# A change to a kernel

A Trainium2 kernel in raw Bass. Each change is traced through the code before it is run; then its result is given, and at the end why.

## The inputs

From the reference program:

~~~python
D_MODEL = 1024
BATCH = 1
SEQ = 1024
DEPTH = 2
DEC_BATCH = 8
DEC_SEQ = 16
PAST_LEN = 2048
CHUNK = 64
N_MIXERS = 2
N_CONV_LAYERS = (DEPTH + 1) // 2
N_HGRN_LAYERS = DEPTH // 2
CONV_K = 31
HG_HEADS = 8
HG_DK = D_MODEL // HG_HEADS
HG_DV = D_MODEL // HG_HEADS
HG_BLOCK = 16
D_FF = 2816
FFN_K = 3
EPS = 1e-6
kernel_name = 'hybrid_conformer_hgrn2_stream_step'
_drawn_inputs = setup_inputs
def setup_inputs(seed: int = 0) -> dict:
    key = jax.random.key(seed)
    ks = iter(jax.random.split(key, 32))
    def nrm(shape, scale):
        return jax.random.normal(next(ks), shape, jnp.float32) * scale
    D, F = D_MODEL, D_FF
    NC, NH = N_CONV_LAYERS, N_HGRN_LAYERS
    return {
        'x_prompt': nrm((BATCH, SEQ, D), 1.0),
        'x_sample': nrm((DEC_BATCH, DEC_SEQ, D), 1.0),
        'cache_conv': nrm((NC, DEC_BATCH, CONV_K - 1, D), 0.5),
        'state_hgrn': nrm((NH, DEC_BATCH, HG_HEADS, HG_DK, HG_DV), 0.5),
        'cache_ffn': nrm((DEPTH, DEC_BATCH, FFN_K - 1, 2 * F), 1.0),
        'norm_mix_w': 1.0 + nrm((DEPTH, D), 0.02),
        'norm_ffn_w': 1.0 + nrm((DEPTH, D), 0.02),
        'norm_final_w': 1.0 + nrm((D,), 0.02),
        'cv_w_pw1': nrm((NC, D, 2 * D), D ** -0.5),
        'cv_b_pw1': nrm((NC, 2 * D), 0.02),
        'cv_w_dw': nrm((NC, CONV_K, D), CONV_K ** -0.5),
        'cv_b_dw': nrm((NC, D), 0.02),
        'cv_ln_g': 1.0 + nrm((NC, D), 0.02),
        'cv_ln_b': nrm((NC, D), 0.02),
        'cv_w_pw2': nrm((NC, D, D), D ** -0.5),
        'cv_b_pw2': nrm((NC, D), 0.02),
        'hg_w_in': nrm((NH, D, 4 * D), D ** -0.5),
        'hg_lb_logits': nrm((NH, D), 0.5),
        'hg_norm_w': 1.0 + nrm((NH, D), 0.02),
        'hg_w_o': nrm((NH, D, D), D ** -0.5),
        'ff_w_up': nrm((DEPTH, D, 2 * F), D ** -0.5),
        'ff_b_up': nrm((DEPTH, 2 * F), 0.02),
        'ff_w_dw': nrm((DEPTH, FFN_K, 2 * F), FFN_K ** -0.5),
        'ff_b_dw': nrm((DEPTH, 2 * F), 0.02),
        'ff_w_down': nrm((DEPTH, F, D), F ** -0.5),
        'ff_b_down': nrm((DEPTH, D), 0.02),
    }
def setup_inputs(seed=0):
    import zlib
    import numpy as np
    out = dict(_drawn_inputs(seed))
    spreads = {}
    factors = {'norm_final_w': 8.2,
     'cv_ln_g': 2.974,
     'cv_ln_b': 3.327,
     'hg_norm_w': 22.359,
     'cv_b_pw2': 2.715,
     'ff_b_dw': 3.55,
     'ff_b_down': 2.781}
    for name, (base, spread) in spreads.items():
        noise = np.random.default_rng([zlib.crc32(name.encode()), seed]).standard_normal(out[name].shape)
        drawn = base * np.exp(spread * noise) if base else spread * noise
        out[name] = __import__('jax').numpy.asarray(drawn.astype(out[name].dtype))
    for name, factor in factors.items():
        out[name] = (out[name] * factor).astype(out[name].dtype)
    return out
~~~

## The kernel

This version passes the check below. Parts that the changes do not touch are left out, as marked.

~~~python
from contextlib import ExitStack
import concourse.bass as bass
from concourse import mybir
ALU = mybir.AluOpType
ACT = mybir.ActivationFunctionType
F32 = mybir.dt.float32
F32R = mybir.dt.float32r
U8 = mybir.dt.uint8
P = 128
D = 1024
SEQ = 1024
NB, NS = 8, 16
T = SEQ + NB * NS
KD = D // P
# ... lines 15 to 20 left out
FT = FF // P
FGROUPS = FT // 2
HEADS = 8
EPS = 1e-6
NCH = 3
COLS = SEQ // BLK + NB
BANK_GROUPS = 12
CW = T // NCH
# ... lines 29 to 31 left out
HALF, SUB = T // 2, T // 4
PAIRS = KD // 2
PRODUCTS = 7
RING = 6
RING_AT = (4, 1, 3, 5, 0, 2)
# ... lines 37 to 42 left out
U_PW2 = U_PW1 + 2 * KD
U_F0 = U_PW2 + KD
U_HG = U_F0 + FFN_UNITS
U_WO = U_HG + HG_BIGS
U_F1 = U_WO + KD
# ... lines 48 to 57 left out
T_F0 = T_PW2 + KD
T_HG = T_F0 + FFN_TILES
T_F1 = T_HG + KD
# ... lines 61 to 97 left out
def up_stored(layer, i, half):
    at = 0 if i == 0 and half == 0 else 6 * (i // 2) + (2 * (i % 2) + 1 if half else 2 if i % 2 else -2)
    return (D_F1 if layer else D_F0) + at
# ... lines 101 to 115 left out
class Count:
    def __init__(self, sem):
        self.sem, self.n, self.i, self.per = sem, 0, 0, 0
    def inc(self, ins):
        self.n += 1
        return ins.then_inc(self.sem, 1)
    def now(self):
        return self.n + self.i * self.per if self.per else self.n
    def enter(self, i, per):
        self.i, self.per, self.start = i, per, self.n
    def leave(self, times):
        assert self.n - self.start == self.per, (self.n - self.start, self.per)
        self.n = self.start + self.per * times
        self.i = self.per = 0
def build(nc, d_w, d_x, d_par, d_taps, d_ffp, d_fhist, d_chist, d_state, d_const, d_mask,
          o_y, o_convp, o_convs, o_hgp, o_hgs, o_ffn):
    with ExitStack() as ctx:
        def sb(name, shape, dt=F32):
            return ctx.enter_context(nc.sbuf_tensor(name, shape, dt))
        def sem(name):
            return ctx.enter_context(nc.semaphore(name))
        RSTD = sb("RSTD", [P, T])
        PAR = sb("PAR", [P, NPAR, KD])
        CONST = sb("CONST", [P, 2 * P + NB])
        IDENT = CONST[:, 0:P]
        ONES = CONST[:, P:2 * P]
        ROWM = CONST[:, 2 * P:2 * P + NB]
        NEG_MEAN = sb("NEG_MEAN", [P, P])[:]
        SMALL = sb("SMALL", [P, 3 + 2 * KD + TCH])
        EPSC = SMALL[:, 0:1]
# ... lines 146 to 150 left out
        ARENA_F = 17664
        XB_LOW = 6 * 4 * HALF + 2 * HALF
        def over(name, at, shape, dt=F32):
            with ExitStack() as here:
                if at:
                    here.enter_context(nc.sbuf_tensor(name + "_at", [P, at], F32))
                return here.enter_context(nc.sbuf_tensor(name, shape, dt))
        X_AT, XH_AT, W_AT = 0, KD * T, 3 * KD * T
        HGA_AT = W_AT + 6 * 1024
# ... lines 160 to 168 left out
        OPS = over("OPS", W_AT, [P, RING, 1024], F32R)
        RAW = [over("RAW0", XH_AT + RAW0_AT, [P, 2, 1024]), over("RAW1", X_AT + 4 * T, [P, 2, 1024])]
        U = over("U", XH_AT + U_AT, [P, 2, 2 + SEQ + NB * (2 + NS)])
        C = over("C", X_AT + KD * T - 2 * (SEQ + NB * (2 + NS)), [P, 2, SEQ + NB * (2 + NS)])
# ... lines 173 to 178 stand in the diff
        WRAW = sb("WRAW", [P, 2, 1024])
        WH = sb("WH", [P, 2, 1024], F32R)
        WL = sb("WL", [P, 2, 1024], F32R)
        HGA = sb("HGA", [P, ARENA_F])
        at = [0]
# ... lines 184 to 202 left out
        at[0] = squares_at
        CSQ = cut(3, T, of=HGA)
        CACC = WT_FLAT[:, 2 * BLK * SW:2 * BLK * SW + T]
        at[0] = 4 * T
# ... lines 207 to 213 left out
        at[0] = 3 * T
        DIAG = cut(T)
        at[0] = XB_LOW
        FFP = cut(2 * FT, 5)
        NEGB = cut(2 * FT)
        CB = cut(2 * FT)
        at[0] = 2 * (ARENA_F // 2) - 2 * T
        assert XB_LOW + 7 * 2 * FT <= at[0]
        FHIST = HGA[:, at[0]:at[0] + 4 * FT * NB].rearrange("p (a b) -> p a b", a=2 * FT)
        UOUT = HGA[:, at[0] + T:at[0] + T + 2 * FT * (2 + 2 * NB)].rearrange("p (a b) -> p a b", a=2 * FT)
        SQ_IN, ACC_IN = cut(1, T), cut(T)
        at[0] = 10 * T
        SQ = cut(2, T)
        ACC = cut(T)
        at[0] = 0
# ... lines 229 to 236 left out
        KT = cut(TCH, P, of=HGA)
        SC = cut(TCH, P, of=HGA)
        OSQ = cut(TCH, P, of=HGA)
        SIN = cut(NB, P, of=HGA)
# ... lines 241 to 246 stand in the diff
        IN_X = {(T4, 1): 0, (T1, 2): 1, (B22, 2): 2, (NT2, 2): 3}
        XL_AT = KD * T
        IN_XH = {(NT3, 2): (XL_AT, 1), (T4, 2): (XL_AT + T, 2), (B11, 2): (XL_AT + 2 * T, 3),
                 (B21, 2): (XL_AT + 3 * T, 4), (T1, 3): (FREE_AT, 4), (B11, 3): (XL_AT + 4 * T, 5),
# ... lines 251 to 266 left out
            return xb(s, p, True)[:, 1, :]
        def half(m, h):
            return X[:, m, h * HALF:(h + 1) * HALF]
# ... lines 270 to 276 stand in the diff
        OPENS = (0, 1, 3)
        def region(i, s):
# ... lines 279 to 292 stand in the diff
        def low_no(layer, s, p):
            return layer * len(LOWS) + LOWS.index((s, p)) + 1
        def sum_no(layer, s, p):
            return layer * len(SUMS) + SUMS.index((s, p)) + 1
        BANKS = ctx.enter_context(nc.psum_tensor("BANKS", [P, 8, 512], F32))
        PS, MB = BANKS[:, 0:2 * NCH, :], BANKS[:, 2 * NCH:8, :]
# ... lines 299 to 306 left out
        def big_place(what, h):
            p = 1 if (what, h) == ("Q", 0) else 0
            return PS[:, p * NCH:(p + 1) * NCH, 0:CW]
# ... lines 310 to 318 stand in the diff
        def part_chunks(l, part):
            if part == "A":
                return 0, A_CHUNKS
# ... lines 322 to 336 left out
        w_split = sem("w_split")
        ps_full = sem("ps_full")
        ps_free = [sem("ps_free0"), sem("ps_free1")]
        mb_full = sem("mb_full")
        mb_free = sem("mb_free")
# ... lines 342 to 364 left out
        sq_add = sem("sq_add")
# ... lines 366 to 373 left out
        var_full, root_rdy, spread_full = sem("var_full"), sem("root_rdy"), sem("spread_full")
# ... lines 375 to 381 left out
        g_rdy = sem("g_rdy")
        g_hi = sem("g_hi")
        g_lo = sem("g_lo")
# ... lines 385 to 390 stand in the diff
        res_kept = [sem(f"res_kept{p}") for p in range(PAIRS)]
        x_back = [sem(f"x_back{m}") for m in range(KD)]
        a_rdy, v_done = sem("a_rdy"), sem("v_done")
        hist_ld, g_kept, g_in = sem("hist_ld"), sem("g_kept"), sem("g_in")
# ... lines 395 to 410 left out
        def third(k):
            return slice(k * CW, (k + 1) * CW)
        def lin(i, per, c):
            return i * per + c if per else c
        def full(eng, n, i=0, per=0):
            eng.wait_ge(ps_full, lin(i, per, n + 1))
        def emptied(eng, n, i=0, per=0):
            eng.wait_ge(ps_free[n % 2], lin(i, per // 2, n // 2 + 1))
        def full_small(eng, what, h):
            eng.wait_ge(s_full, small_no(what, h) + 1)
        def emptied_small(eng, what, h):
            eng.wait_ge(s_free[small_place(what)], small_rank(what, h) + 1)
        def full_big(eng, what, h):
            eng.wait_ge(a_full, big_no(what, h) + 1)
        def emptied_big(eng, what, h):
            eng.wait_ge(a_free, big_no(what, h) + 1)
        def unit_tile(u):
# ... lines 428 to 431 left out
            if u < U_F0:
                return T_PW2 + u - U_PW2
            if u < U_HG:
                return ffn(u - U_F0, T_F0)
            if u < U_F1:
# ... lines 437 to 442 stand in the diff
                for t in range(2):
                    taps = bass.AP(WPD.tensor, (c * P + q * BLK) * WPAD + (1 - t) * BLK,
                                   [[1, BLK], [WPAD, BLK], [1, BLK]])
                    eng.dma_start(WT[own, :, t, own], taps).then_inc(wt_in, 16)
        block = ctx.enter_context(nc.Block())
        @block.sync
        def _(sp):
            def load(u, s):
                sp.dma_start(WRAW[:, s, :], d_w[u]).then_inc(raw_ld[s], 16)
            sp.dma_start(X[:, 0, :], d_x[0]).then_inc(x_in[0], 16)
            load(0, 0)
            for m in range(1, KD):
                sp.dma_start(X[:, m, :], d_x[m]).then_inc(x_in[m], 16)
                if m == 3:
# ... lines 457 to 471 stand in the diff
                def x_again(m):
                    sp.wait_ge(res_kept[m // 2], 32 * (layer + 1))
# ... lines 474 to 488 stand in the diff
                x_again(5)
                done(T1)
                x_again(6)
                done(NT3)
                down_load(1)
                x_again(7)
# ... lines 495 to 500 stand in the diff
            sp.wait_ge(wp_rdy, 1)
            sp.dma_start(WPD.rearrange("c p m -> p c m"), WP).then_inc(wp_out, 16)
            sp.wait_ge(wp_out, 16)
            sp.wait_ge(wt_zero, 1)
            blocks(sp, TOEPLITZ[0])
# ... lines 506 to 511 stand in the diff
                sp.wait_ge(w_split, u - 1)
                sp.dma_start(WRAW[:, u % 2, :], d_w[STORED[big]]).then_inc(raw_ld[u % 2], 16)
            for m in range(KD):
                u, cols = U_WO + m, slice(m * P, (m + 1) * P)
                sp.wait_ge(w_split, u - 1)
                of_heads = WRAW[:, u % 2, :].rearrange("p (h c) -> p h c", h=HEADS)
                sp.dma_start(of_heads[:, 0:HEADS - 1, :],
# ... lines 519 to 524 stand in the diff
                    sp.wait_ge(y_rdy, (KD - Y_POOL) * c + m - Y_POOL + 1)
                    sp.dma_start(o_y[m, :, third(c)], X[:, m, third(c)]).then_inc(outs, 16)
        @block.gpsimd
        def _(pool):
            def split(u, used=None):
# ... lines 530 to 541 left out
                nc.gpsimd.tensor_tensor(WL[:, s, :], WRAW[:, s, :], WH[:, s, :].bitcast(F32),
                                        ALU.subtract).then_inc(w_split, 1)
            def square(q0, m, sq=SQ, acc=ACC):
                pool.wait_ge(sq_rdy, q0 + m + 1)
                a = sq[:, m % sq.shape[1], :]
                if m == 0:
                    nc.gpsimd.tensor_copy(acc, a).then_inc(sq_add, 1)
                else:
# ... lines 550 to 556 stand in the diff
                    pool.wait_ge(op_lo, PRODUCTS * gi + 4)
                elif gi:
                    pool.wait_ge(op_lo, PRODUCTS * gi - 1)
# ... lines 560 to 583 stand in the diff
                up_low(i, layer, NT3, tmp(1))
                up_low(i, layer, B22, tmp(0))
# ... lines 586 to 594 stand in the diff
                pool.wait_ge(g_hi, layer * FGROUPS + 1)
                pool.wait_ge(up_done, PRODUCTS * (layer * FT + FT - 1) + NT2 + 1)
                nc.gpsimd.tensor_tensor(GHL[0][:, 1], GR[:], GHL[0][:, 0].bitcast(F32), ALU.subtract).then_inc(g_lo, 1)
                split(u0, used=(PRODUCTS * FT * (layer + 1) - 3, up_done))
# ... lines 599 to 604 stand in the diff
            split(1)
            pool.wait_ge(sq_add, Q_N0 + KD)
# ... lines 607 to 613 left out
            pool.wait_ge(mb_full, M_N0 + NCH)
# ... lines 615 to 617 left out
            for k in range(1, EARLY):
# ... lines 619 to 624 left out
                nc.gpsimd.tensor_tensor(MSUM, MSUM, X[:, k, :], ALU.add).then_inc(msum, 1)
# ... lines 626 to 628 left out
            for p in range(NCH * KD // 2):
                pool.wait_ge(ysq_rdy, 2 * p + 2)
                nc.gpsimd.tensor_tensor(LSQ[:, 2 * p, :], LSQ[:, 2 * p, :], LSQ[:, 2 * p + 1, :], ALU.add
                                        ).then_inc(pair_rdy, 1)
            for c in range(NCH):
# ... lines 634 to 641 stand in the diff
            for m in range(KD - 3):
                square(Q_HG, m)
            split(U_HG + 1)
            for m in range(KD - 3, KD):
# ... lines 646 to 653 stand in the diff
                square(Q_FIN, m)
            pool.wait_ge(x_scaled, Y_POOL)
# ... lines 656 to 661 left out
        def _(pe):
# ... lines 663 to 680 left out
            def big(n, u, i=0, per_n=0, per_u=0, lows=None, hand_over=False, between=None):
                pe.wait_ge(w_split, lin(i, per_u, u + 1))
# ... lines 683 to 688 left out
                product(n, parts, lows, hand_over, between).then_inc(ps_full, 1)
            def stats(m0, q0, acc=ACC):
                pe.wait_ge(sq_add, q0 + KD)
                for c in range(NCH):
                    if m0 + c >= 2:
                        pe.wait_ge(mb_free, m0 + c - 1)
                    nc.tensor.matmul(MB[:, (m0 + c) % 2, 0:CW], ONES, acc[:, third(c)],
                                     start=True, stop=True).then_inc(mb_full, 1)
            def ffn(layer, t0, u0, m0, q0, last=None):
                def product_part(i, s, pairs):
                    r = PRODUCTS * (layer * FT + i) + s
                    w, out = op(r), region(i, s)
                    for p in pairs:
# ... lines 702 to 704 left out
                        for q, (a, b) in enumerate(((0, 0), (0, 1), (1, 0))):
                            for c in range(2):
                                cols = slice(c * SUB, (c + 1) * SUB)
                                ins = nc.tensor.matmul(out[:, cols], w[:, a, p, :], x[:, b, cols],
                                                       start=s in OPENS and p == 0 and q == 0,
                                                       stop=p == PAIRS - 1 and q == 2, skip_group_check=True)
                    if p == PAIRS - 1:
# ... lines 712 to 718 stand in the diff
                        elif i == 1:
                            pe.wait_ge(mb_free, m0 + NCH)
                        else:
                            pe.wait_ge(read_v, 4 * (gi - 1))
                    elif s == B21:
                        if i == 0:
                            emptied(pe, t0 - 1)
                        else:
                            pe.wait_ge(read_v, 4 * (gi - 1) + 1)
                    elif s == NT2:
                        pe.wait_ge(read_a, 3 * gi + 1)
# ... lines 730 to 737 stand in the diff
                        pe.wait_ge(read_a, 3 * gi + 3)
                    else:
                        pe.wait_ge(read_v, 4 * gi + 2)
                every = range(PAIRS)
                for s in range(PRODUCTS):
                    ready(0, s)
                    product_part(0, s, every)
# ... lines 745 to 753 stand in the diff
                        product_part(i, s, every)
                pe.wait_ge(read_v, 4 * FT * (layer + 1) - 1)
                for j in range(FGROUPS):
                    pe.wait_ge(g_lo, layer * FGROUPS + j + 1)
                    for m in range(KD):
                        n, v = t0 + KD * j + m, u0 + 2 * j + m // 4
                        if m % 4 == 0:
                            pe.wait_ge(w_split, v + 1)
# ... lines 762 to 804 left out
            def first_unit():
# ... lines 806 to 811 left out
                for k in range(KD + 1):
# ... lines 813 to 815 left out
                    if k == 1:
                        pe.wait_ge(w_split, 1)
# ... lines 818 to 843 left out
                big(pw1_tile("V", c), U_PW1 + 2 * c + 1, between=with_conv(c - 1) if c - 1 in TOEPLITZ else None)
# ... lines 845 to 947 left out
                            ins = nc.tensor.matmul(big_place("V", 0)[:, c, :], w, x[:, k, third(c)],
                                                   start=(k == 0 and q == 0), stop=(k == KD - 1 and q == 2))
# ... lines 950 to 1021 left out
                    nc.tensor.matmul(chunk("O", c), VT[:, c, :], SC[:, c, :], start=True, stop=c in (0, PCH))
                    if 0 < c < PCH:
                        nc.tensor.matmul(chunk("O", c), ST[:, c - 1, :], q[:, c * P:(c + 1) * P],
                                         start=False, stop=True)
                for b in range(NB):
                    a = PCH * P + b * NS
                    ins = nc.tensor.matmul(chunk("O", PCH)[:, b * NS:(b + 1) * NS], SIN[:, b, :],
                                           q[:, a:a + NS], start=False, stop=True, skip_group_check=True)
                ins.then_inc(s_full, 1)
            def sums(h):
# ... lines 1032 to 1229 left out
        def _(act):
# ... lines 1231 to 1351 left out
            for c in range(NCH):
                for k in range(KD):
                    act.wait_ge(yn_rdy, KD * c + k + 1)
                    x = X[:, k, third(c)]
                    A(x, x, ACT.Silu, bias=PAR[:, C_LNB, k:k + 1], scale=PAR[:, C_LNG, k:k + 1]).then_inc(ln_out, 1)
# ... lines 1357 to 1364 left out
            def ffn(layer, t0, m0, q0, gain, late):
                def keep(m):
                    act.dma_start(XKEPT[m], X[:, m, :]).then_inc(res_kept[m // 2], 16)
                def square(m):
                    if m:
                        act.wait_ge(sq_add, q0 + m)
                    A(SQ_IN[:, 0, :], X[:, m, :], ACT.Square).then_inc(sq_rdy, 1)
                def freed(s, p):
                    if (s, p) == (B22, 2):
                        act.wait_ge(xb_lo, low_no(layer, T4, 1))
                        act.wait_ge(res_kept[1], 32 * (layer + 1))
                    elif (s, p) in IN_XH:
                        k = IN_XH[s, p][1]
                        full(act, t0 - 1) if k == KD else act.wait_ge(x_used, late + k)
# ... lines 1379 to 1382 left out
                def high(s, p):
                    freed(s, p)
                    out, g = xb(s, p)[:, 0, :], PAR[:, gain, 2 * p:2 * p + 1]
                    if s == B11:
                        ins = A(out, half(2 * p, 0), ACT.Identity, scale=g)
                    elif s == B21:
                        ins = A(out, half(2 * p + 1, 0), ACT.Identity, scale=PAR[:, gain, 2 * p + 1:2 * p + 2])
                    elif s == B22:
                        act.wait_ge(xb_y, layer * PAIRS + p + 1)
                        ins = A(out, whole(s, p), ACT.Identity)
                    else:
                        act.wait_ge(xb_sum, sum_no(layer, s, p))
# ... lines 1395 to 1412 stand in the diff
                        act.wait_ge(op_sum, 4 * gi + n)
                        source = tmp(t)
                    A(op(r)[:, 0], source, ACT.Copy).then_inc(op_hi, 1)
                xf = x_final(t0)
                xf(0)
                act.dma_start(FFP, d_ffp[layer]).then_inc(fpar_in, 16)
# ... lines 1419 to 1424 stand in the diff
                    xf(2 * p + 1)
                    keep(2 * p + 1)
                    square(2 * p + 1)
                    high(B21, p)
                    scaled(p)
                    for s in (NT2, T1, NT3, B22, T4):
                        high(s, p)
                for m in (4, 5):
# ... lines 1433 to 1438 stand in the diff
                xf(6)
                keep(6)
                square(6)
# ... lines 1442 to 1465 stand in the diff
                    A(U[:, half, 2:2 + HALF], region(i, s), ACT.Copy).then_inc(read_a, 1)
                def second_half(i, s, half):
                    A(U[:, half, 2 + HALF:2 + SEQ], region(i, s)[:, 0:SEQ - HALF], ACT.Copy)
                    A(streams(half), region(i, s)[:, SEQ - HALF:].rearrange("p (b s) -> p b s", b=NB), ACT.Copy
                      ).then_inc(read_a, 1)
                def tap(i, half):
                    gi, at = layer * FT + i, 2 * i + half
                    if half:
                        act.wait_ge(read_v, 4 * gi + 4)
                    else:
                        act.wait_ge(a_rdy, gi + 1)
                    if gi:
                        act.wait_ge(g_rdy, gi)
                        if half == 0:
                            act.wait_ge(g_kept, 32 * gi)
                    A(C[:, half, :], U[:, half, 2:EXT], ACT.Identity, bias=CB[:, at:at + 1],
                      scale=FFP[:, at, FW2:FW2 + 1]).then_inc(tap_done, 1)
                    bias = FFP[:, at, FBU:FBU + 1]
# ... lines 1484 to 1494 left out
                def done(i, s):
                    act.wait_ge(up_done, PRODUCTS * (layer * FT + i) + s + 1)
                def load_gates(j):
                    act.dma_start(GR[:], GKEPT[layer, 2 * j:2 * j + 2].rearrange("g p t -> p g t")).then_inc(g_in, 16)
# ... lines 1499 to 1506 left out
                for i in range(FT):
                    gi = layer * FT + i
# ... lines 1509 to 1516 left out
                    done(i, B11)
                    if gi:
# ... lines 1519 to 1537 stand in the diff
                        gates_high(0)
                    done(i, T1)
                    if gi:
                        act.wait_ge(v_done, gi)
# ... lines 1542 to 1547 stand in the diff
                act.wait_ge(g_lo, layer * FGROUPS + 1)
                load_gates(1)
# ... lines 1550 to 1553 left out
                act.wait_ge(av, ac.now())
# ... lines 1555 to 1576 left out
            def tokens(what, h, dst):
# ... lines 1578 to 1584 left out
            def root(h):
                full_small(act, "SUM", h)
                if h == HEADS - 1:
                    stream_root()
                A(flat(OSQ)[:, 0:SEQ], small("SUM"), ACT.Sqrt, bias=EPSC, scale=1.0 / P
                  ).then_inc(s_free[small_place("SUM")], 1)
# ... lines 1591 to 1598 left out
            def output_of(h):
                full_small(act, "O", h)
                act.wait_ge(norm_rdy, h)
                A(flat(OSQ), small("O"), ACT.Square).then_inc(osq_rdy, 1)
                if h == 0:
                    act.wait_ge(kept, 16 * KD)
                A(X[:, h, :], small("O"), ACT.Copy).then_inc(s_free[small_place("O")], 1)
# ... lines 1606 to 1693 left out
        def _(dve):
# ... lines 1695 to 1752 left out
            def glu_of(c):
                xc, x_str, glu, g_str = glu_parts(c)
                g_new, s_new, n = glu[:, HIST:HIST + SEQ], g_str[:, :, HIST:HIST + NS], pw1_tile("V", c)
# ... lines 1756 to 1762 left out
                bias = PAR[:, C_BA, c:c + 1]
# ... lines 1764 to 1767 left out
            SUMS = MB.rearrange("p b w -> p (b w)")
# ... lines 1769 to 1898 left out
            def add(n, m, bias=None, i=0, per=0):
# ... lines 1900 to 1906 left out
            def operands(layer, t0, gain, late, finish):
                def g(m):
                    return PAR[:, gain, m:m + 1]
                def freed(s, p):
                    if (s, p) in IN_X:
                        dve.wait_ge(res_kept[IN_X[s, p] // 2], 32 * (layer + 1))
                    elif (s, p) in IN_XH:
                        k = IN_XH[s, p][1]
                        full(dve, t0 - 1) if k == KD else dve.wait_ge(x_used, late + k)
                def summed(s, p):
                    freed(s, p)
                    if s != T1:
                        dve.wait_ge(xb_sum, sum_no(layer, NT2 if s == T4 else T1, p))
                    if s in (NT2, NT3):
                        dve.wait_ge(xb_y, layer * PAIRS + p + 1)
                    out = whole(s, p)
                    if s == T1:
                        emptied(dve, t0 - KD + 2 * p)
                        ins = V.tensor_tensor(out, half(2 * p, 1), half(2 * p, 0), ALU.subtract)
                    elif s == T4:
                        ins = V.scalar_tensor_tensor(out=out, in0=half(2 * p + 1, 0), scalar=g(2 * p + 1),
                                                     in1=whole(NT2, p), op0=ALU.mult, op1=ALU.add)
                    else:
                        ins = V.scalar_tensor_tensor(out=out, in0=whole(T1, p) if s == NT2 else half(2 * p, 1),
                                                     scalar=g(2 * p), in1=whole(B22, p),
                                                     op0=ALU.mult, op1=ALU.subtract)
                    ins.then_inc(xb_sum, 1)
                def lower(s, p):
                    dve.wait_ge(xb_hi, high_no(layer, s, p))
                    out, high = xb(s, p)[:, 1, :], xb(s, p)[:, 0, :].bitcast(F32)
                    if s in (B11, B21, T1):
                        m = 2 * p + (s == B21)
                        source = whole(T1, p) if s == T1 else half(m, 0)
                        ins = V.scalar_tensor_tensor(out=out, in0=source, scalar=g(m), in1=high,
                                                     op0=ALU.mult, op1=ALU.subtract)
                    else:
                        ins = V.tensor_tensor(out, whole(s, p), high, ALU.subtract)
                    ins.then_inc(xb_lo, 1)
                def tables():
# ... lines 1946 to 1954 left out
                    dc.inc(V.tensor_tensor(CB, CB, col(FBD), ALU.add))
                    dc.inc(V.tensor_scalar(NEGB, col(FBU), -1.0, None, ALU.mult))
# ... lines 1957 to 1962 stand in the diff
                    summed(NT2, p)
                    summed(NT3, p)
                    summed(T4, p)
# ... lines 1966 to 1979 left out
                for s in (T4, B21):
                    lower(s, 2)
                lower(B11, 3)
# ... lines 1983 to 1991 stand in the diff
                add(T_PW2 + m, m, C_BPW2)
            operands(0, T_F0, C_FFN0, 0, finish_pw2)
            def ffn(layer, t0, m0, bias, hand_over):
                def tables():
                    dve.wait_ge(hist_ld, 16 * (layer + 1))
                    V.tensor_tensor(FHIST, FHIST, FFP[:, :, FBU:FBU + 1].broadcast_to([P, 2 * FT, 2 * NB]),
# ... lines 1998 to 2006 stand in the diff
                    return U[:, half, 2 + SEQ:].rearrange("p (b s) -> p b s", b=NB)
                R_STREAMS = RSTD[:, SEQ:T].rearrange("p (b s) -> p b s", b=NB)
                def done(i, s):
                    dve.wait_ge(up_done, PRODUCTS * (layer * FT + i) + s + 1)
# ... lines 2011 to 2020 left out
                def a_first(i):
                    done(i, B21)
                    dve.wait_ge(read_a, 3 * (layer * FT + i) + 1)
                    V.tensor_tensor(prompt(0, 0, HALF), region(i, B21), prompt(0, 0, HALF), ALU.add).then_inc(read_v, 1)
# ... lines 2025 to 2039 left out
                def v_first(i):
                    done(i, T4)
                    V.tensor_tensor(prompt(1, 0, HALF), region(i, T4), RSTD[:, 0:HALF], ALU.mult).then_inc(read_v, 1)
# ... lines 2043 to 2208 left out
            def picks(l, part, h):
# ... lines 2210 to 2215 left out
                to = SC[:, c0:c1, :].rearrange("p c (g f m) -> p c g f m", f=4, m=m)
# ... lines 2217 to 2500 left out
~~~

## The check

Each version is built for the chip and then run in the instruction-level simulator with its race detector on. The run must end, and the outputs must be finite and agree with the reference within bounds. A version can fail by a data race, a semaphore race, a deadlock, NaN or inf, wrong values, a read of memory that it has not written, or a refusal by the build. The simulator fills memory that was never written with NaN and refuses most reads of bytes that still belong to an earlier tile. The race detector takes semaphore waits and drains, with what follows from them, as order. Queue order serves between TensorE's matmuls and transposes, except in the row-tile case below; on another engine it does not order a compute instruction's write after an earlier compute instruction's read, whatever the distance. It also counts as data races, when nothing orders them, two engines on one PSUM bank and 32-partition quadrant, reads included; two matmuls from different row tiles of one tiling mode into one bank and quadrant; and two Pool instructions in which different Q7 cores both read or both write the same 16 partitions, the cores being counted from each operand's start partition. A wait on an engine's compute instruction covers its earlier compute instructions. Most reads of SBUF or PSUM bytes last written under another tensor's name are refused, padding included.

## Change 1, to the kernel above

~~~diff
--- before.py
+++ after.py
@@ -173,6 +173,7 @@
         GR = over("GR", HGA_AT, [P, 2, T])
         GHL = [over("GHL0", HGA_AT + 2 * T, [P, 2, 2, T], F32R), over("GHL1", HGA_AT + 6 * T, [P, 2, 2, T], F32R)]
         FDIAG = over("FDIAG", HGA_AT, [P, T])
+        PRE_OUT = [over(f"PRE{o}", HGA_AT + (7 + 2 * o) * T, [P, 1024], F32R) for o in range(2)]
         X = sb("X", [P, KD, T])
         XH = sb("XH", [P, KD, T], F32R)
         XL = sb("XL", [P, KD, T], F32R)
@@ -241,6 +242,8 @@
         ST = cut(PCH, P, of=HGA)
         VM = cut(NB, P, of=HGA)
         MASK = cut(LEVELS * P // 4, of=HGA).bitcast(U8).rearrange("p (l c) -> p l c", l=LEVELS)
+        PRE_RAW = [HGA[:, (2 * a + 1) * T:(2 * a + 1) * T + 1024] for a in range(2)]
+        OPKEPT = nc.dram_tensor("ops_kept", [2, PRODUCTS, P, 1024], F32, kind="Internal").ap()
         XKEPT = nc.dram_tensor("x_kept", [KD, P, T], F32, kind="Internal").ap()
         GKEPT = nc.dram_tensor("g_kept", [2, FT, P, T], F32, kind="Internal").ap()
         T1, NT2, NT3, B11, B21, B22, T4 = 3, 2, 4, 0, 1, 5, 6
@@ -270,7 +273,17 @@
         def op(r):
             return OPS[:, RING_AT[r % (PRODUCTS * FT) % RING], :].rearrange("p (h k c) -> p h k c", h=2, k=PAIRS)
         def raw(i, a, b):
-            return RAW[i % 2][:, a, :].rearrange("p (k h c) -> p h k c", h=2, c=P)[:, b]
+            return RAW[(i + 1) % 2][:, a, :].rearrange("p (k h c) -> p h k c", h=2, c=P)[:, b]
+        def raw_no(layer, i):
+            return layer * (FT // 2 - (1 - i % 2)) + (i + 1) // 2
+        def row_no(layer, i):
+            return layer * (FT - 1) + i - 1
+        def pre_raw(a, b):
+            return PRE_RAW[a].rearrange("p (k h c) -> p h k c", h=2, c=P)[:, b]
+        def pre_out(n):
+            return PRE_OUT[n % 2][:].rearrange("p (h k c) -> p h k c", h=2, k=PAIRS)
+        PRE_ORDER = (B11, B21, T4, T1, NT3, NT2, B22)
+        PRE_SPLIT = 4
         def tmp(t):
             return TMP[:, t, :].rearrange("p (k c) -> p k c", k=PAIRS)
         REGION = ((0, 6), (4, 4), (0, 6), (2, 2), (0, 6), (2, 2), (0, 6))
@@ -279,14 +292,14 @@
             at = REGION[s][i % 2] * 512 + REGION_AT
             return FLAT[:, at:at + HALF]
         HIGHS = [(s, p) for p in range(2) for s in (B11, B21, NT2, T1, NT3, B22, T4)]
-        HIGHS += [(T1, 2), (NT2, 2), (B22, 2), (NT3, 2), (B11, 2), (T4, 2), (B21, 2), (B11, 3)]
-        HIGHS += [(B21, 3), (T1, 3), (NT2, 3), (NT3, 3), (T4, 3), (B22, 3)]
+        HIGHS += [(T1, 2), (NT2, 2), (B22, 2), (NT3, 2), (B11, 2), (T4, 2), (B21, 2), (B11, 3), (T1, 3)]
+        HIGHS += [(B21, 3), (NT2, 3), (NT3, 3), (T4, 3), (B22, 3)]
         LOWS = [(s, p) for p in range(2) for s in (B11, B21, NT2, T1, NT3, B22, T4)]
         LOWS += [(T1, 2), (NT2, 2), (NT3, 2), (B22, 2), (B11, 2), (T4, 2), (B21, 2), (B11, 3)]
         LOWS += [(B21, 3), (NT2, 3), (T1, 3), (NT3, 3), (B22, 3), (T4, 3)]
         LAST_LOW = (T4, 3)
         SUMS = [(s, p) for p in range(2) for s in (T1, NT2, NT3, T4)]
-        SUMS += [(T1, 2), (NT2, 2), (NT3, 2), (T4, 2), (T1, 3), (NT2, 3), (NT3, 3), (T4, 3)]
+        SUMS += [(T1, 2), (NT2, 2), (NT3, 2), (T4, 2), (T1, 3), (NT2, 3), (T4, 3), (NT3, 3)]
         assert len(set(HIGHS)) == len(set(LOWS)) == PRODUCTS * PAIRS == len(HIGHS) == len(LOWS) and len(set(SUMS)) == 16
         def high_no(layer, s, p):
             return layer * len(HIGHS) + HIGHS.index((s, p)) + 1
@@ -310,9 +323,9 @@
         def small(what):
             p = small_place(what)
             return FLAT[:, SMALL_AT[p]:SMALL_AT[p] + (SEQ if p else T)]
-        SUM_ORDER = (2, 0, 1)
-        def sums_of(c):
-            return BANKS[:, 2, 0:CW] if c == 2 else MB[:, c, 0:CW]
+        ROOTS = ((6, 0, 512), (7, 512, 1024), (6, 1024, T))
+        def sums_of(bank, a, b):
+            return BANKS[:, bank, 0:b - a]
         STREAM_SUMS = FLAT[:, SMALL_AT[0] + T:SMALL_AT[0] + T + P]
         def chunk(what, c):
             return small(what)[:, c * P:(c + 1) * P]
@@ -385,6 +398,8 @@
         a_full, a_free = sem("a_full"), sem("a_free")
         bank_read = sem("bank_read")
         up_raw = [sem("up_raw0"), sem("up_raw1")]
+        pre_in, pre_own, pre_rdy, pre_kept = sem("pre_in"), sem("pre_own"), sem("pre_rdy"), [sem("pre_kept0"), sem("pre_kept1")]
+        op_in = [sem(f"op_in{s}") for s in range(PRODUCTS)]
         op_sum, op_hi, op_lo = sem("op_sum"), sem("op_hi"), sem("op_lo")
         xb_y, xb_sum, xb_hi, xb_lo = sem("xb_y"), sem("xb_sum"), sem("xb_hi"), sem("xb_lo")
         up_done, read_a, read_v = sem("up_done"), sem("read_a"), sem("read_v")
@@ -437,6 +452,9 @@
                 assert u >= U_WO, u
                 return T_HG + u - U_WO
             return ffn(u - U_F1, T_F1)
+        def prepared(eng, layer):
+            for o in range(2):
+                eng.wait_ge(pre_kept[o], 16 * ((PRODUCTS + 1 - o) // 2) * (layer + 1))
         def blocks(eng, c):
             for q in range(4):
                 own = slice(q * BLK, (q + 1) * BLK)
@@ -457,15 +475,19 @@
                     load(1, 1)
             def ffn(layer, u0):
                 def up_load(i):
-                    if i == 0:
+                    if i == 1:
                         sp.wait_ge(x_used, layer * (KD - 1) + 2)
-                    elif i == 1:
+                    elif i == 2:
                         sp.wait_ge(xb_lo, low_no(layer, *LAST_LOW))
                         sp.wait_ge(res_kept[2], 32 * (layer + 1))
                     else:
-                        sp.wait_ge(op_lo, PRODUCTS * (layer * FT + i - 1))
+                        sp.wait_ge(op_lo, PRODUCTS * (row_no(layer, i) - 1))
+                    slot = (i + 1) % 2
                     for a in range(2):
-                        sp.dma_start(RAW[i % 2][:, a, :], d_w[up_stored(layer, i, a)]).then_inc(up_raw[i % 2], 16)
+                        sp.dma_start(RAW[slot][:, a, :], d_w[up_stored(layer, i, a)]).then_inc(up_raw[slot], 16)
+                def op_load(s):
+                    out = OPS[:, RING_AT[s % RING], :].bitcast(F32)
+                    sp.dma_start(out, OPKEPT[layer, s]).then_inc(op_in[s], 16)
                 def down_load(x):
                     u = u0 + x
                     sp.dma_start(WRAW[:, u % 2, :], d_w[down_stored(layer, x)]).then_inc(raw_ld[u % 2], 16)
@@ -474,15 +496,29 @@
                     sp.dma_start(regained(m), XKEPT[m]).then_inc(x_back[m], 16)
                 def done(s):
                     sp.wait_ge(up_done, PRODUCTS * (layer * FT + FT - 1) + s + 1)
-                for i in range(FT):
+                t0 = T_F1 if layer else T_F0
+                prepared(sp, layer)
+                sp.wait_ge(w_split, u0)
+                op_load(B21)
+                op_load(NT3)
+                full(sp, t0 - 2)
+                op_load(B11)
+                op_load(B22)
+                up_load(1)
+                full(sp, t0 - 1)
+                op_load(NT2)
+                op_load(T1)
+                sp.wait_ge(up_done, PRODUCTS * layer * FT + B11 + 1)
+                op_load(T4)
+                for i in range(2, FT):
                     up_load(i)
-                sp.wait_ge(op_lo, PRODUCTS * (layer * FT + FT - 1))
-                x_again(0)
                 done(B11)
                 x_again(1)
                 x_again(2)
                 done(B21)
                 down_load(0)
+                sp.wait_ge(op_lo, PRODUCTS * row_no(layer, FT))
+                x_again(0)
                 x_again(3)
                 x_again(4)
                 done(NT2)
@@ -495,6 +531,13 @@
                 for x in range(2, FFN_UNITS):
                     sp.wait_ge(w_split, u0 + x - 1)
                     down_load(x)
+            def pre_load(layer):
+                for a in range(2):
+                    sp.dma_start(PRE_RAW[a], d_w[up_stored(layer, 0, a)]).then_inc(pre_in, 16)
+            def pre_keep(layer, n0, n1):
+                for n in range(n0, n1):
+                    sp.wait_ge(pre_rdy, PRODUCTS * layer + n + 1)
+                    sp.dma_start(OPKEPT[layer, PRE_ORDER[n]], PRE_OUT[n % 2][:].bitcast(F32)).then_inc(pre_kept[n % 2], 16)
             for u in range(2, 4):
                 sp.wait_ge(w_split, u - 1)
                 load(u, u % 2)
@@ -506,6 +549,12 @@
             for u in range(4, U_F0):
                 sp.wait_ge(w_split, u - 1)
                 load(u, u % 2)
+                if u == U_PW2 + 3:
+                    sp.wait_ge(spread_full, NCH)
+                    pre_load(0)
+                    pre_keep(0, 0, PRE_SPLIT)
+                elif u == U_PW2 + 4:
+                    pre_keep(0, PRE_SPLIT, PRODUCTS)
             ffn(0, U_F0)
             for a, big in enumerate(BIGS):
                 u = U_HG + a
@@ -519,6 +568,13 @@
                              d_w[W_OF_HEAD0:W_OF_HEAD0 + W_STEP * (HEADS - 2) + 1:W_STEP, :, cols]
                              .rearrange("h p c -> p h c")).then_inc(raw_ld[u % 2], 16)
                 sp.dma_start(of_heads[:, HEADS - 1, :], d_w[D_F1 - 1, :, cols]).then_inc(raw_ld[u % 2], 16)
+                if m == 2:
+                    full_small(sp, "O", HEADS - 1)
+                    pre_load(1)
+                elif m == 3:
+                    pre_keep(1, 0, PRE_SPLIT)
+                elif m == 4:
+                    pre_keep(1, PRE_SPLIT, PRODUCTS)
             ffn(1, U_F1)
             for c in range(NCH):
                 for m in range(Y_POOL, KD):
@@ -550,7 +606,7 @@
                     pool.wait_ge(sq_add, q0 + m)
                     nc.gpsimd.tensor_tensor(acc, acc, a, ALU.add).then_inc(sq_add, 1)
             def up_sum(i, layer, n, out, a, b, how):
-                gi = layer * FT + i
+                gi = row_no(layer, i)
                 if n:
                     pool.wait_ge(op_sum, 4 * gi + n)
                 if n >= 2:
@@ -560,24 +616,20 @@
                 nc.gpsimd.tensor_tensor(tmp(out), a, b, how).then_inc(op_sum, 1)
             def up_low(i, layer, s, source):
                 r = PRODUCTS * (layer * FT + i) + s
-                pool.wait_ge(op_hi, r + 1)
+                pool.wait_ge(op_hi, PRODUCTS * row_no(layer, i) + s + 1)
                 nc.gpsimd.tensor_tensor(op(r)[:, 1], source, op(r)[:, 0].bitcast(F32), ALU.subtract).then_inc(op_lo, 1)
             def up_first(i, layer):
                 for s, b in ((B11, 0), (B21, 1)):
                     up_low(i, layer, s, raw(i, 0, b))
             def up_one(i, layer, t0):
-                gi = layer * FT + i
-                pool.wait_ge(up_raw[i % 2], 32 * (gi // 2 + 1))
-                if i == 0:
+                pool.wait_ge(up_raw[(i + 1) % 2], 32 * raw_no(layer, i))
+                if i == 1:
                     pool.wait_ge(x_used, layer * (KD - 1) + 3)
                 up_sum(i, layer, 0, 0, raw(i, 1, 0), raw(i, 1, 1), ALU.add)
                 up_sum(i, layer, 1, 1, raw(i, 0, 0), tmp(0), ALU.subtract)
-                if i:
-                    up_first(i, layer)
-            def up_rest(i, layer, between=None):
+                up_first(i, layer)
+            def up_rest(i, layer):
                 up_low(i, layer, NT2, tmp(1))
-                if between is not None:
-                    between()
                 up_low(i, layer, T1, tmp(0))
                 up_sum(i, layer, 2, 0, raw(i, 0, 1), tmp(1), ALU.add)
                 up_sum(i, layer, 3, 1, raw(i, 1, 0), raw(i, 0, 0), ALU.subtract)
@@ -586,9 +638,7 @@
                 up_low(i, layer, T4, raw(i, 1, 1))
             def ffn(layer, u0, t0, q0):
                 square(q0, KD - 2, SQ_IN, ACC_IN)
-                up_first(0, layer)
-                up_one(0, layer, t0)
-                up_rest(0, layer, lambda: square(q0, KD - 1, SQ_IN, ACC_IN))
+                square(q0, KD - 1, SQ_IN, ACC_IN)
                 for i in range(1, FT):
                     up_one(i, layer, t0)
                     up_rest(i, layer)
@@ -599,6 +649,30 @@
                 split(u0 + 1, used=(PRODUCTS * FT * (layer + 1), up_done))
                 for u in range(u0 + 2, u0 + FFN_UNITS):
                     split(u)
+            po = Count(pre_own)
+            def prepare(layer, n0, n1):
+                sums = {T1: ((1, 1), (1, 0), ALU.add), NT3: ((1, 0), (0, 0), ALU.subtract),
+                        NT2: ((0, 0), (1, 1), ALU.subtract), B22: ((0, 1), (0, 0), ALU.add)}
+                source = {B11: (0, 0), B21: (0, 1), T4: (1, 1)}
+                if n0 == 0:
+                    pool.wait_ge(pre_in, 32 * (layer + 1))
+                for n in range(n0, n1):
+                    s = PRE_ORDER[n]
+                    if s in sums:
+                        to, other, how = sums[s]
+                        if n:
+                            pool.wait_ge(pre_rdy, PRODUCTS * layer + n)
+                        po.inc(nc.gpsimd.tensor_tensor(pre_raw(*to), pre_raw(*to), pre_raw(*other), how))
+                        pool.wait_ge(pre_own, po.now())
+                    else:
+                        to = source[s]
+                    of_buffer = layer * ((PRODUCTS + 1 - n % 2) // 2) + n // 2
+                    if of_buffer:
+                        pool.wait_ge(pre_kept[n % 2], 16 * of_buffer)
+                    po.inc(nc.gpsimd.tensor_copy(pre_out(n)[:, 0], pre_raw(*to)))
+                    pool.wait_ge(pre_own, po.now())
+                    nc.gpsimd.tensor_tensor(pre_out(n)[:, 1], pre_raw(*to), pre_out(n)[:, 0].bitcast(F32), ALU.subtract
+                                            ).then_inc(pre_rdy, 1)
             half = 2 * BLK * SW
             nc.gpsimd.memset(WT_FLAT[:, 0:half], 0.0)
             split(0)
@@ -634,8 +708,11 @@
                 for k in range(1, KD, 2):
                     pool.wait_ge(ln_out, KD * c + k + 1)
                     nc.gpsimd.tensor_copy(XH[:, k, third(c)], X[:, k, third(c)]).then_inc(ln_hi_pool, 1)
+            prepare(0, 0, PRE_SPLIT)
             for m in range(KD - 2):
                 split(U_PW2 + 2 + m)
+                if m == 0:
+                    prepare(0, PRE_SPLIT, PRODUCTS)
                 square(Q_F0, m, SQ_IN, ACC_IN)
             ffn(0, U_F0, T_F0, Q_F0)
             split(U_HG)
@@ -646,8 +723,11 @@
                 square(Q_HG, m)
             for u in range(U_HG + 2, U_WO + 2):
                 split(u)
+            prepare(1, 0, PRE_SPLIT)
             for m in range(KD - 2):
                 split(U_WO + 2 + m)
+                if m == 0:
+                    prepare(1, PRE_SPLIT, PRODUCTS)
                 square(Q_F1, m, SQ_IN, ACC_IN)
             ffn(1, U_F1, T_F1, Q_F1)
             for m in range(KD - 2):
@@ -712,7 +792,10 @@
                         ins.then_inc(up_done, 1)
                 def ready(i, s):
                     gi = layer * FT + i
-                    pe.wait_ge(op_lo, PRODUCTS * gi + s + 1)
+                    if i:
+                        pe.wait_ge(op_lo, PRODUCTS * row_no(layer, i) + s + 1)
+                    else:
+                        pe.wait_ge(op_in[s], 16 * (layer + 1))
                     if s == B11:
                         if i == 0:
                             emptied(pe, t0 - 2)
@@ -730,8 +813,6 @@
                     elif s == T1:
                         if i:
                             pe.wait_ge(read_v, 4 * (gi - 1) + 3)
-                        else:
-                            pe.wait_ge(mb_free, m0 + 1)
                     elif s == NT3:
                         pe.wait_ge(read_a, 3 * gi + 2)
                     elif s == B22:
@@ -745,9 +826,15 @@
                     if s == NT2:
                         pe.wait_ge(sq_add, q0 + KD)
                         pe.wait_ge(mb_free, m0)
-                        for c in SUM_ORDER:
-                            nc.tensor.matmul(sums_of(c), ONES, ACC_IN[:, third(c)], start=True, stop=True
-                                             ).then_inc(mb_full, 1)
+                        tokens = ROOTS[0:2]
+                    elif s == T1:
+                        pe.wait_ge(mb_free, m0 + 1)
+                        tokens = ROOTS[2:]
+                    else:
+                        continue
+                    for bank, a, b in tokens:
+                        nc.tensor.matmul(sums_of(bank, a, b), ONES, ACC_IN[:, a:b], start=True, stop=True
+                                         ).then_inc(mb_full, 1)
                 for i in range(1, FT):
                     for s in range(PRODUCTS):
                         ready(i, s)
@@ -1395,18 +1482,11 @@
                         ins = A(out, whole(s, p), ACT.Identity, scale=g) if s == T1 else A(out, whole(s, p), ACT.Identity)
                     ins.then_inc(xb_hi, 1)
                 def cast(i, s):
-                    gi = layer * FT + i
-                    r = PRODUCTS * gi + s
-                    if i == 0 and s < RING:
-                        act.wait_ge(w_split, U_F1 if layer else U_F0)
-                        if s in (0, 5):
-                            full(act, t0 - 2)
-                        elif s in (2, 3):
-                            full(act, t0 - 1)
-                    else:
-                        act.wait_ge(up_done, r - RING + 1)
+                    gi = row_no(layer, i)
+                    r = PRODUCTS * (layer * FT + i) + s
+                    act.wait_ge(up_done, r - RING + 1)
                     if s in (B11, B21, T4):
-                        act.wait_ge(up_raw[i % 2], 32 * (gi // 2 + 1))
+                        act.wait_ge(up_raw[(i + 1) % 2], 32 * raw_no(layer, i))
                         source = raw(i, 1, 1) if s == T4 else raw(i, 0, s)
                     else:
                         n, t = {NT2: (2, 1), T1: (1, 0), NT3: (4, 1), B22: (3, 0)}[s]
@@ -1419,6 +1499,7 @@
                 for p in range(2):
                     if p:
                         xf(2)
+                        prepared(act, layer)
                     keep(2 * p)
                     square(2 * p)
                     high(B11, p)
@@ -1433,6 +1514,7 @@
                     xf(m)
                     keep(m)
                     square(m)
+                A(RSTD[:, 0:1], EPSC, ACT.Sqrt)
                 scaled(2)
                 for s in (T1, NT2, B22):
                     high(s, 2)
@@ -1442,24 +1524,22 @@
                 for s in (NT3, B11, T4, B21):
                     high(s, 2)
                 high(B11, 3)
-                cast(0, 0)
-                cast(0, 1)
+                high(T1, 3)
                 xf(7)
                 scaled(3)
                 high(B21, 3)
                 square(7)
-                cast(0, 2)
-                cast(0, 3)
-                for s in (T1, NT2, NT3, T4, B22):
-                    high(s, 3)
-                keep(7)
-                A(RSTD[:, 0:1], EPSC, ACT.Sqrt)
-                act.wait_ge(sq_add, q0 + KD)
-                act.dma_start(FHIST, d_fhist[layer]).then_inc(hist_ld, 16)
-                def roots():
-                    for n, c in enumerate(SUM_ORDER):
-                        act.wait_ge(mb_full, m0 + n + 1)
-                        A(RSTD[:, third(c)], sums_of(c), ACT.Sqrt, bias=EPSC, scale=1.0 / D).then_inc(mb_free, 1)
+                high(NT2, 3)
+                def rest_of_highs():
+                    for s in (NT3, T4, B22):
+                        high(s, 3)
+                    keep(7)
+                    act.wait_ge(sq_add, q0 + KD)
+                    act.dma_start(FHIST, d_fhist[layer]).then_inc(hist_ld, 16)
+                def root(n):
+                    bank, a, b = ROOTS[n]
+                    act.wait_ge(mb_full, m0 + n + 1)
+                    A(RSTD[:, a:b], sums_of(bank, a, b), ACT.Sqrt, bias=EPSC, scale=1.0 / D).then_inc(mb_free, 1)
                 def streams(half):
                     return U[:, half, 2 + SEQ:].rearrange("p (b s) -> p b s", b=NB)[:, :, 2:]
                 def first_half(i, s, half):
@@ -1519,19 +1599,20 @@
                         act.wait_ge(ca_done, gi)
                     first_half(i, B11, 0)
                     if i == 0:
-                        for s in (4, 5):
-                            cast(0, s)
-                    cast(i, 6)
-                    if i:
+                        rest_of_highs()
+                    else:
+                        cast(i, 6)
                         silu(i - 1)
-                    if i < FT - 1:
+                    if i == FT - 1:
+                        load_gates(0)
+                    elif i:
                         cast(i + 1, 0)
-                    else:
-                        load_gates(0)
                     done(i, NT2)
                     second_half(i, NT2, 0)
                     if i == 0:
-                        roots()
+                        root(0)
+                        root(1)
+                        cast(1, 0)
                     if i < FT - 1:
                         cast(i + 1, 1)
                     else:
@@ -1542,6 +1623,8 @@
                     second_half(i, T1, 1)
                     if i:
                         spill(i - 1)
+                    else:
+                        root(2)
                     if i < FT - 1:
                         for s in range(2, RING):
                             cast(i + 1, s)
@@ -1957,6 +2040,8 @@
                 for p in range(2):
                     finish(2 * p)
                     finish(2 * p + 1)
+                    if p:
+                        prepared(dve, layer)
                     summed(T1, p)
                     lower(B11, p)
                     lower(B21, p)
@@ -1983,9 +2068,10 @@
                 finish(7)
                 summed(NT2, 3)
                 lower(B21, 3)
+                summed(T4, 3)
+                lower(NT2, 3)
                 summed(NT3, 3)
-                summed(T4, 3)
-                for s in (NT2, T1, NT3, B22, T4):
+                for s in (T1, NT3, B22, T4):
                     lower(s, 3)
             def finish_pw2(m):
                 dve.wait_ge(x_in[m], 32)
@@ -1998,9 +2084,9 @@
                                     ALU.subtract).then_inc(tab_rdy, 1)
                     dve.wait_ge(tab_rdy, layer + 1)
                 def roots():
-                    for n, c in enumerate(SUM_ORDER):
+                    for n, (bank, a, b) in enumerate(ROOTS):
                         dve.wait_ge(mb_free, m0 + n + 1)
-                        dc.inc(V.reciprocal(RSTD[:, third(c)], RSTD[:, third(c)]))
+                        dc.inc(V.reciprocal(RSTD[:, a:b], RSTD[:, a:b]))
                 def prompt(half, a=0, b=SEQ):
                     return U[:, half, 2 + a:2 + b]
                 def streams(half):
~~~

### Trace

1. The hunks, in order.
- `PRE_OUT[o]`: two new F32R tensors, 1024 floats each, aliased by `over` onto `HGA` at 7T and 9T.
- `PRE_RAW[a]`: slices of `HGA` at T and 3T. `OPKEPT`: new DRAM tensor.
- `raw` slot becomes `(i+1)%2`; new `raw_no`, `row_no`, `PRE_ORDER`, `PRE_SPLIT`.
- `HIGHS` and `SUMS` reordered.
- `ROOTS` replaces `SUM_ORDER`: banks 6, 7, 6.
- New semaphores `pre_in`, `pre_own`, `pre_rdy`, `pre_kept[2]`, `op_in[7]`; helper `prepared`.
- Sync: `up_load` from i=1, `op_load` DMAs into `OPS`, `x_again(0)` moved, `pre_load`, `pre_keep`.
- Pool: row 0 removed, `prepare` added.
- PE: `ready(0,s)` waits on `op_in`; sums split after NT2 and T1.
- ACT: `cast(0,*)` removed, `rest_of_highs`, `root(n)`, dummy Sqrt moved.
- DVE: `prepared`, reordered `summed`/`lower`, `roots` over `ROOTS`.

2. Counters. T=1152, FT=22. `raw_no(0,i)`: i=1 gives 1 (slot 0), i=2 gives 1 (slot 1), i=21 gives 11, i=20 gives 10. Layer 1: i=1 gives 12, i=2 gives 11. Slot 0 has 11 loads per layer and slot 1 has 10, so these match. `up_load(3)` waits `op_lo >= 7*(2-1)`, row 1 finished, whose `up_low` waited on `op_hi`, so both readers of slot 0 are done. `row_no(layer,FT)` = 21(layer+1), the full count. Row 21 uses slot 0, the slot the old last row did not use, and `x_again(0)` now sits behind that wait; `regained` is left out.

3. `pre_kept`. Even n (0,2,4,6) gives 4 stores, odd gives 3; `prepared` waits 64 and 48 per layer. `of_buffer` for n=2 is 1, n=6 is 3, layer 1 n=0 is 4, n=1 is 3. Can two stores share a semaphore in flight? Store n+2 waits `pre_rdy`, which follows the pool's wait on store n. Only one at a time.

4. Values in `prepare`. Write a0=raw(0,0), a1=raw(0,1), b0, b1. Old: T1=b0+b1, NT2=a0−T1, B22=a1+NT2, NT3=b0−a0. New, in place: (1,1) becomes b1+b0; (1,0) becomes b0−a0; (0,0) becomes a0−T1; (0,1) becomes a1+NT2. B11, B21 and T4 are taken first. Each overwrite waits `pre_rdy >= 7*layer+n`, covering the earlier pool reads. The values agree.

5. Sync and pool, a cycle? `pre_keep(0,0,4)` comes after `load(U_PW2+3)` and needs `prepare(0,0,4)`, which precedes `split(U_PW2+2)` and needs only `pre_in` and `pre_kept`. `load(U_PW2+4)` waits `w_split >= U_PW2+3`, given by `split(U_PW2+2)`; `prepare(0,4,7)` follows directly and its stores are issued right after that load. In layer 1 `pre_load(1)` is at m=2, whose load waits `w_split >= U_WO+1`, given before `prepare(1,..)`; the first four stores come at m=3, which waits `w_split >= U_WO+2`, given by `split(U_WO+1)`, also before `prepare`. `pre_rdy` n=2 needs store 0, issued in that block. No cycle forms.

6. List order against issue order. ACT: `high(B11,3)`, T1, B21, NT2, then NT3, T4, B22, equal to `HIGHS`. DVE sums for p=3: T1, NT2, T4, NT3, equal to `SUMS`. Lows: B21, NT2, T1, NT3, B22, T4, equal to `LOWS`. `lower(T1,3)` follows `summed(NT3,3)` and needs `high(T1,3)`, issued early. `done(0,B11)` on ACT now precedes `rest_of_highs`. PE reaches T1 only after the sums, which need `sq_add`, and `square(7)` is before that point. `high(NT3,3)` needs DVE sums and `x_used`, which PE raises before row 0. The body of `roots` callers and lines 702–704 are left out; the printed waits show no cycle.

7. Banks 6 and 7. The first sums follow product NT2; `ready(0,NT2)` waited `read_a >= 3gi+1`. The third sum into bank 6 waits `mb_free >= m0+1`, raised by `root(0)`. `root(1)` reads bank 7 and PE writes bank 6, different banks. `root(2)` is issued before `cast(1,2)`; row 1's B11 into region 6 waits `mb_free >= m0+NCH`. The removed `mb_free, m0+1` wait on T1 guarded bank 2, which no longer holds sums. Is `root(2)` reachable? It needs product T1, which needs `op_in[T1]` and the low of (T1,3), both independent of it. `RSTD[:,0:HALF]` in `v_first` spans roots 0 and 1; the DVE call site of `roots` is left out.

8. `OPS` slots. `RING_AT` maps B11→4, B21→1, NT2→3, T1→5, NT3→0, B22→2, T4→4. The sync waits copy those of the removed `cast(0,s)`: `w_split >= u0` for all, `full(t0-2)` for s=0,5, `full(t0-1)` for s=2,3, `up_done >= B11+1` for T4. `cast(1,0)` writes r=7, slot of B21, after `up_done >= 2`. These close.

9. Names and bytes. `PRE_OUT` is written by pool under its own name and read under it. `PRE_RAW` is written and read as `HGA`. `SQ_IN`/`ACC_IN` sit at ARENA_F−2T and above, 15360 onwards, clear of 9T+1024 = 11392. `OSQ` in layer 1 is still written by `root(7)` after `full_small("O",7)`; the PE reads of `SC`, `VT`, `ST`, `SIN` are covered by that wait. The offsets of `KT`, `SC`, `OSQ` depend on lines 229–236, left out. T, 3T, 7T and 9T with gaps look chosen around them, but nothing printed settles the overlap. In layer 0 `spread_full >= NCH` guards `DIAG` (3T) and `LSQ`; their last readers are left out. `prepared` on ACT and DVE before pair 1 orders the `xb` writes after the stores; the placement of pair 0 is left out.

10. Legality of the new operands. `out = OPS[:, slot, :].bitcast(F32)` is the destination of a sync DMA, and `nc.tensor.matmul(out[:, cols], w[:, a, p, :], ...)` then reads the same bytes as float32r through `op(r)`. The Trainium skill, "DMA: Bandwidth & Descriptors", states that a float32r destination always casts and that casting is GpSimd only; the bitcast makes the DMA a plain F32 copy, legal on SP. Does the build accept a float32r matmul operand whose writer typed it F32? The Trainium skill does not say. Every printed writer of `OPS`, `WH`, `WL` in the passing code writes as F32R, and `bitcast(F32)` there appears only on reads, so this write is a new kind. The data itself was rounded by the pool's F32R writes into `PRE_OUT`.

11. Neighbours. The moved `A(RSTD[:, 0:1], EPSC, ACT.Sqrt)` writes `RSTD`; `root(0)` rewrites it on ACT after many semaphore-carrying ACT instructions that PE waited on through `xb_hi`, `xb_lo` and `mb_full`, which orders it. Pool operands all start at partition 0 with 128 partitions.

12. Weighing. Counters, values, banks and ring slots close on printed lines. Open places: the F32-typed DMA feeding a float32r matmul (step 10), which would be met at build, and arena overlaps (step 9), a possible race resting on unseen offsets. No printed line proves either one. The riskiest new access that can be traced is `op_load(T4)` over B11's slot, closed by `sp.wait_ge(up_done, PRODUCTS * layer * FT + B11 + 1)`. The forecast is a pass, with a build refusal next and a race after it.

Verdict before the run: it passes the check (chance of passing: 50 in 100).

### Result

The version passed the check. It also gave the right result on a Trainium2 chip.

## Why change 1 passed

A near version failed with a data race:

~~~text
PsumBankConflict: PSUM bank conflict (core 0): DVE READ(BANKS) and the earlier PE WRITE(BANKS) both use PSUM bank 5, partitions 0-31, and nothing orders them: the earlier instruction is PE instruction #2208 and engine DVE is only synchronized with PE instructions through #2181.
Prior Instruction I-4967 :  PE Matmult out=[dt.float32@BANKS_set+2848:[[4096, 128], [1, 128]]] in=[dt.float32@HGA_set+17536:[[17664, 128], [1, 128]], dt.float32@CONST_set+128:[[264, 128], [1, 128]]] start_tensor_calc=True stop_tensor_calc=True tile_size=(128, 128) tile_position=(0, 0)  update:S[mb_full]++1
[cut]
~~~

From that version to this one (the hunks that bear on the fault; one other is left out):

~~~diff
--- before.py
+++ after.py
@@ -324,7 +324,7 @@
             p = small_place(what)
             return FLAT[:, SMALL_AT[p]:SMALL_AT[p] + (SEQ if p else T)]
-        ROOTS = ((6, 0, 0, 512), (7, 0, 512, 1024), (5, HALF // 2, 1024, T))
-        def sums_of(bank, at, a, b):
-            return BANKS[:, bank, at:at + b - a]
+        ROOTS = ((6, 0, 512), (7, 512, 1024), (6, 1024, T))
+        def sums_of(bank, a, b):
+            return BANKS[:, bank, 0:b - a]
         STREAM_SUMS = FLAT[:, SMALL_AT[0] + T:SMALL_AT[0] + T + P]
         def chunk(what, c):
@@ -827,7 +827,13 @@
                         pe.wait_ge(sq_add, q0 + KD)
                         pe.wait_ge(mb_free, m0)
-                        for bank, at, a, b in ROOTS:
-                            nc.tensor.matmul(sums_of(bank, at, a, b), ONES, ACC_IN[:, a:b], start=True, stop=True
-                                             ).then_inc(mb_full, 1)
+                        tokens = ROOTS[0:2]
+                    elif s == T1:
+                        pe.wait_ge(mb_free, m0 + 1)
+                        tokens = ROOTS[2:]
+                    else:
+                        continue
+                    for bank, a, b in tokens:
+                        nc.tensor.matmul(sums_of(bank, a, b), ONES, ACC_IN[:, a:b], start=True, stop=True
+                                         ).then_inc(mb_full, 1)
                 for i in range(1, FT):
                     for s in range(PRODUCTS):
@@ -1531,8 +1537,8 @@
                     act.wait_ge(sq_add, q0 + KD)
                     act.dma_start(FHIST, d_fhist[layer]).then_inc(hist_ld, 16)
-                def roots():
-                    for n, (bank, at, a, b) in enumerate(ROOTS):
-                        act.wait_ge(mb_full, m0 + n + 1)
-                        A(RSTD[:, a:b], sums_of(bank, at, a, b), ACT.Sqrt, bias=EPSC, scale=1.0 / D).then_inc(mb_free, 1)
+                def root(n):
+                    bank, a, b = ROOTS[n]
+                    act.wait_ge(mb_full, m0 + n + 1)
+                    A(RSTD[:, a:b], sums_of(bank, a, b), ACT.Sqrt, bias=EPSC, scale=1.0 / D).then_inc(mb_free, 1)
                 def streams(half):
                     return U[:, half, 2 + SEQ:].rearrange("p (b s) -> p b s", b=NB)[:, :, 2:]
@@ -1605,5 +1611,6 @@
                     second_half(i, NT2, 0)
                     if i == 0:
-                        roots()
+                        root(0)
+                        root(1)
                         cast(1, 0)
                     if i < FT - 1:
@@ -1617,4 +1624,6 @@
                     if i:
                         spill(i - 1)
+                    else:
+                        root(2)
                     if i < FT - 1:
                         for s in range(2, RING):
~~~

The easiest place to break was the PSUM home of the three token sums. The near version put the third at `(5, HALF // 2, 1024, T)` and issued all three after product NT2. With `REGION[B21] = (4, 4)` and HALF = 576 floats, more than a 512-float bank, B21's region runs from bank 4 into bank 5. The message's output offset 2848 = 5·512 + 288 is that third sum, updating `mb_full`. The DVE reader is cut from the message. It is likely `a_first`, which reads `region(i, B21)` after waiting only on `up_done` for B21 and `read_a`, both earlier than the sum matmul.

The rule is in the message and in the Trainium skill, "PSUM — Partial Sum Buffer": two engines on one bank and quadrant collide even at different columns.

This version uses `ROOTS = ((6, 0, 512), (7, 512, 1024), (6, 1024, T))`, banks that no product region of row 0 uses: `REGION[B11] = (0, 6)` puts B11 at bank 0 on row 0 and at bank 6 only on odd rows. The first two sums follow `pe.wait_ge(mb_free, m0)`. The third sum reuses bank 6 after T1, behind `pe.wait_ge(mb_free, m0 + 1)`, which `root(0)` raises. Row 1's B11 then waits `mb_free, m0 + NCH`. The near version on a chip: not run.

The trace in hindsight. Step 7 decided it: the second use of bank 6 is closed by `mb_free >= m0+1`, and row 1's B11 by `m0+NCH`. Step 7 cites the wrong wait for the first sums: `read_a >= 3gi+1` guards row 0's region at bank 0, not banks 6 and 7.

Step 11 is false in "PE waited on through `xb_hi`, `xb_lo` and `mb_full`". PE increments `mb_full`; ACT waits on it in `root(0)`. The printed chain is `square(7)` → `sq_rdy` → `sq_add` → the PE sum → `mb_full`.

The result settles step 10: the build accepted the F32-bitcast DMA into `OPS`, and the chip result was right. The arena overlaps of step 9 raised no race or stale read.

Steps 6, 7 (the DVE `roots` call site) and 9 rested on left-out lines.

To carry over. When a small matmul output is placed in spare PSUM columns, work out which banks each neighbouring region spans (a 576-float region crosses into a second bank), and find a wait that orders the write against every other engine's access to that bank, not just to those columns.
